# A change to a kernel

A Trainium2 kernel in raw Bass. Each change is traced through the code before it is run; then its result is given, and at the end why.

## The inputs

From the reference program:

~~~python
D_MODEL = 2048
BATCH = 1
SEQ = 256
DEPTH = 2
DEC_BATCH = 8
DEC_SEQ = 8
PAST_LEN = 2048
PAGE_SIZE = 128
N_MIXERS = 2
N_ATTN_LAYERS = (DEPTH + 1) // 2
N_POOL_LAYERS = DEPTH // 2
N_HEADS = 8
HEAD_DIM = D_MODEL // N_HEADS // 2
V_DIM = 2 * HEAD_DIM
N_META = 16
POOL_WINDOWS = (2, 4, 8, 16)
N_POOL_GROUPS = len(POOL_WINDOWS)
POOL_GROUP_DIM = D_MODEL // N_POOL_GROUPS
POOL_STATE = max(POOL_WINDOWS) - 1
D_FF = ((8 * D_MODEL + 3 * 256 - 1) // (3 * 256)) * 256
Q_BLOCK = 128
RMS_EPS = 1e-6
SUBLN_EPS = 1e-5
NEG_INF = -1e30
kernel_name = "hybrid_diffattn_pool_decoder_step"
_drawn_inputs = setup_inputs
def setup_inputs(seed: int = 0) -> dict:
    key = jax.random.key(seed)
    ks = jax.random.split(key, 24)
    n_pages = PAST_LEN // PAGE_SIZE
    n_pool_pages = (DEC_BATCH * n_pages * 5 + 3) // 4
    f32 = jnp.float32
    nrm = lambda k, s, sc: jax.random.normal(k, s, f32) * sc
    page_table = jax.random.permutation(ks[5], n_pool_pages)[:DEC_BATCH * n_pages]
    page_table = page_table.reshape(DEC_BATCH, n_pages).astype(jnp.int32)
    return {
        "x_prompt": nrm(ks[0], (BATCH, SEQ, D_MODEL), 1.0),
        "x_sample": nrm(ks[1], (DEC_BATCH, DEC_SEQ, D_MODEL), 1.0),
        "cache_k": nrm(ks[2], (N_ATTN_LAYERS, n_pool_pages, PAGE_SIZE, 2 * N_HEADS, HEAD_DIM), 1.0),
        "cache_v": nrm(ks[3], (N_ATTN_LAYERS, n_pool_pages, PAGE_SIZE, N_HEADS, V_DIM), 1.0),
        "state_pool": nrm(ks[4], (N_POOL_LAYERS, DEC_BATCH, POOL_STATE, D_MODEL), 1.0),
        "page_table": page_table,
        "meta_tokens": nrm(ks[6], (N_META, D_MODEL), 1.0),
        "mix_norm": 1.0 + nrm(ks[7], (DEPTH, D_MODEL), 0.1),
        "ffn_norm": 1.0 + nrm(ks[8], (DEPTH, D_MODEL), 0.1),
        "final_norm": 1.0 + nrm(ks[9], (D_MODEL,), 0.1),
        "w_qkv": nrm(ks[10], (N_ATTN_LAYERS, D_MODEL, 3 * D_MODEL), D_MODEL ** -0.5),
        "lambda_q1": nrm(ks[11], (N_ATTN_LAYERS, HEAD_DIM), 0.1),
        "lambda_k1": nrm(ks[12], (N_ATTN_LAYERS, HEAD_DIM), 0.1),
        "lambda_q2": nrm(ks[13], (N_ATTN_LAYERS, HEAD_DIM), 0.1),
        "lambda_k2": nrm(ks[14], (N_ATTN_LAYERS, HEAD_DIM), 0.1),
        "subln_gain": 1.0 + nrm(ks[15], (N_ATTN_LAYERS, V_DIM), 0.1),
        "w_o": nrm(ks[16], (N_ATTN_LAYERS, D_MODEL, D_MODEL), D_MODEL ** -0.5),
        "w_pool": nrm(ks[17], (N_POOL_LAYERS, N_POOL_GROUPS, POOL_GROUP_DIM, POOL_GROUP_DIM), POOL_GROUP_DIM ** -0.5),
        "pool_scale": 1.0 + nrm(ks[18], (N_POOL_LAYERS, D_MODEL), 0.1),
        "w_gate_up": nrm(ks[19], (DEPTH, D_MODEL, 2 * D_FF), D_MODEL ** -0.5),
        "w_down": nrm(ks[20], (DEPTH, D_FF, D_MODEL), D_FF ** -0.5),
    }
def setup_inputs(seed=0):
    import zlib
    import numpy as np
    out = dict(_drawn_inputs(seed))
    spreads = {}
    factors = {'lambda_q2': 64.0, 'lambda_k2': 27.384}
    for name, (base, spread) in spreads.items():
        noise = np.random.default_rng([zlib.crc32(name.encode()), seed]).standard_normal(out[name].shape)
        drawn = base * np.exp(spread * noise) if base else spread * noise
        out[name] = __import__('jax').numpy.asarray(drawn.astype(out[name].dtype))
    for name, factor in factors.items():
        out[name] = (out[name] * factor).astype(out[name].dtype)
    return out
~~~

## The kernel

This version passes the check below. Parts that the changes do not touch are left out, as marked.

~~~python
from contextlib import ExitStack
import numpy as np
import concourse.bass as bass
from concourse import mybir
F32 = mybir.dt.float32
F32R = mybir.dt.float32r
I32 = mybir.dt.int32
ALU = mybir.AluOpType
ACT = mybir.ActivationFunctionType
AX = mybir.AxisListType
P = 128
D = 2048
DC = D // P
SEQ, META = 256, 16
NB, NT = 8, 8
TP = META + SEQ
TS = NB * NT
T = TP + TS
ROWS = (128, 128, T - 256)
TAIL = TP - 256
H, DH, VD = 8, 128, 256
SUBS = 2 * H
F = 5632
FC = F // P
PAGE, NPAGE = 128, 16
# ... lines 26 to 31 left out
UNIT = 2048
RAW, SPLIT = 4, 2
BLOCKS = FC // 4
U_Q = 0
U_WO = U_Q + 16
U_F0 = U_WO + 16
U_PG = U_F0 + 12 * BLOCKS
# ... lines 39 to 48 stand in the diff
KV_BLOCKS = 2 * H
KV_RAW, KV_HI = 3, 2
KV_STEPS = 16
def projections():
    chunks, ends = {}, {}
    for h in range(1, H):
        for i in range(2):
            t = KV_STEPS * (h - 1) + 8 * i
# ... lines 57 to 59 left out
    return chunks, ends
KV_AT, KV_END = projections()
# ... lines 62 to 70 stand in the diff
        if first:
            return 4 * NB if i == NEW_SEQ[0] else 5 * NB
        return g - 1
# ... lines 74 to 85 stand in the diff
    return order
PAGE_ORDER = page_order()
IN_STEPS = [x for x in PAGE_ORDER if x[0] != "w"]
# ... lines 89 to 98 stand in the diff
    return out
PAGE_SLOT = page_slots()
# ... lines 101 to 174 left out
        for tile, (at, lo, hi) in enumerate(BAND_AT):
# ... lines 176 to 178 left out
    at, n = {}, 0
    for name, a in constants().items():
        at[name] = (n, n + a.shape[1])
# ... lines 182 to 184 left out
def trunk(nc, x_prompt, x_sample, cache_k, cache_v, state_pool, page_table, meta_tokens, mix_norm, ffn_norm,
# ... lines 186 to 190 left out
    with ctx:
        arena = {"at": nc.sbuf_base}
        def place(name, shape, dt=F32, at=None):
            size = 4
            for n in shape[1:]:
                size *= n
            if at is None:
                at = (arena["at"] + 63) // 64 * 64
                arena["at"] = at + size
            return nc.alloc_sbuf_tensor_at(name, shape, dt, offset=at)
# ... lines 201 to 206 left out
        x_at = region(2 * DC * T * 4)
        xhi = place("xhi", [P, DC, T], F32R, x_at)
        xlo = place("xlo", [P, DC, T], F32R, x_at + DC * T * 4)
        raw = [place(f"raw{i}", [P, UNIT]) for i in range(RAW)]
# ... lines 211 to 217 left out
        io2_tm = place("io2_tm", [P, 3, D], F32, x_at)
# ... lines 219 to 247 left out
        state_tm = place("state_tm", [P, D], F32, band_at + 4 * BAND_W * 4)
        assert 3 * D * 4 + 4 * BAND_W * 4 + D * 4 <= 2 * DC * T * 4
        z = hT_at
        kv_raw = [place(f"kv_raw{i}", [P, 1024], F32, z + i * 4096) for i in range(KV_RAW)]
        kv_lo = [place(f"kv_lo{i}", [P, 1024], F32R, z + i * 4096) for i in range(KV_RAW)]; z += KV_RAW * 4096
# ... lines 253 to 259 stand in the diff
        k_tm = place("k_tm", [P, 3, VD], F32, z); z += 3 * VD * 4
        v_tm = [place(f"v_tm{i}", [P, 2, VD], F32, z + i * 2 * VD * 4) for i in range(2)]; z += 2 * 2 * VD * 4
        vTh = place("vTh", [P, 2, T], F32, z); z += 2 * T * 4
# ... lines 263 to 272 stand in the diff
        sc_new = [place(f"sc_new{i}", [P, ROWS[2]], F32, z + i * ROWS[2] * 4) for i in range(2)]
        z += 2 * ROWS[2] * 4
        assert z <= b_at + DC * T * 4
        z = c_at
        v_new = place("v_new", [P, D], F32, z); z += D * 4
        k_new = place("k_new", [P, SUBS, ROWS[2]], F32, z); z += SUBS * ROWS[2] * 4
# ... lines 279 to 320 left out
        ident, comb, alibi = cs("ident"), cs("comb"), cs("alibi")
# ... lines 322 to 336 left out
        ps = [ctx.enter_context(nc.psum_tensor(f"ps{b}", [P, 512], F32)) for b in range(8)]
# ... lines 338 to 342 left out
        unit_used = [sem(f"unit_used{i}") for i in range(SPLIT)]
        bank_full = [sem(f"bank_full{b}") for b in range(8)]
        bank_free = [sem(f"bank_free{b}") for b in range(8)]
        ident_in, consts_in, gains_in, lams_in, ids_in, bands_in, state_in, back_in = map(
# ... lines 347 to 356 left out
        padded, cleared, sign_step, qp_set, qn_set = map(sem, ("padded", "cleared", "sign_step", "qp_set", "qn_set"))
        kv_full = [sem(f"kv_full{i}") for i in range(KV_RAW)]
        kv_hi_set, kv_split, kv_used, kv_fm, kv_turned, kv_act, kv_dve, kn_set = map(
            sem, ("kv_hi_set", "kv_split", "kv_used", "kv_fm", "kv_turned", "kv_act", "kv_dve", "kn_set"))
        kt_full, kt_act, kt_dve = map(sem, ("kt_full", "kt_act", "kt_dve"))
        s_full, s_out, smax_step, smax, sexp, sums_run, pt_full, pt_out, v_done, o_upd = map(
            sem, ("s_full", "s_out", "smax_step", "smax", "sexp", "sums_run", "pt_full", "pt_out", "v_done", "o_upd"))
        n_full, n_out, nmax_step, nmax, nexp, n_sums, nt_full, nt_out, nv_done, n_upd, n_clear = map(
            sem, ("n_full", "n_out", "nmax_step", "nmax", "nexp", "n_sums", "nt_full", "nt_out", "nv_done", "n_upd",
                  "n_clear"))
# ... lines 367 to 383 left out
        block = ctx.enter_context(nc.Block())
# ... lines 385 to 424 left out
        def tile_of(n):
            h, k = divmod(n, 3)
            qt = 2 - k
            return h, qt, (P, P, TAIL)[qt], (P, 2 * P, TP)[qt], qt + 1
        def tile_at(t, phase):
            for n in range(TILES):
# ... lines 431 to 436 stand in the diff
            return before(phase, bank, full) + k + 1
        @block.sync
        def _(sp):
            def load(src, n, i=0, step=0, dst=None):
                slot, turn = nth(n, RAW, i, step)
                if n >= RAW:
                    half_slot, half_turn = nth(n - RAW, SPLIT, i, step)
                    sp.wait_ge(split_ready[half_slot], half_turn + 1)
                out = raw[slot][:, :] if dst is None else dst(raw[slot])
                sp.dma_start(out, src).then_inc(raw_full[slot], 16)
# ... lines 447 to 452 left out
            xp = x_prompt.rearrange("b t d -> (b t) d")
            xs = x_sample.rearrange("b t d -> (b t) d")
            def rows(dst, at, done):
                sp.dma_start(dst[0:META, 0, at], meta_tokens[:, at]).then_inc(done, 16)
                sp.dma_start(dst[META:P, 0, at], xp[0:P - META, at]).then_inc(done, 16)
                sp.dma_start(dst[:, 1, at], xp[P - META:2 * P - META, at]).then_inc(done, 16)
                sp.dma_start(dst[0:TAIL, 2, at], xp[2 * P - META:SEQ, at]).then_inc(done, 16)
                sp.dma_start(dst[TAIL:ROWS[2], 2, at], xs[:, at]).then_inc(done, 16)
# ... lines 461 to 465 left out
            def kv_load(n):
                block, part = divmod(n, 4)
                col = (1 + block % 2) * D + VD * (block // 2)
                if n >= KV_RAW:
                    sp.wait_ge(kv_used, n - KV_RAW + 1)
# ... lines 471 to 475 left out
            sp.wait_ge(ids_in, 16)
            def page(flat, at):
                n = sp.value_load(page_ids[0:1, at:at + 1], min_val=0, max_val=NPOOLED - 1)
                return flat[bass.ds(n * PAGE, PAGE), :]
            def page_used(n):
                kind, at = IN_STEPS[n]
                if kind == "k":
                    sp.wait_ge(kt_full, 4 * at + 4)
                else:
                    sp.wait_ge(v_done, at + 1)
            n = 0
            for kind, at in PAGE_ORDER:
# ... lines 488 to 490 left out
                slot, _, had = PAGE_SLOT[n]
                if had is not None:
                    page_used(had)
# ... lines 494 to 499 stand in the diff
                sp.dma_start(pages[slot][:, :], src).then_inc(page_full[slot], 16)
                n += 1
            for j in range(RAW):
                page_used(max(n for n in range(len(IN_STEPS)) if PAGE_SLOT[n][0] == j))
                load(cols256(wo, 1024 * (j % 2), 256 * (j // 2)), U_WO + j, dst=as8)
# ... lines 505 to 507 left out
            def ffn(layer, base):
# ... lines 509 to 514 left out
                def down(n, row, i, step):
                    for d in range(4):
                        src = dn[bass.ds(layer * F + row, 512), 512 * d:512 * d + 512]
# ... lines 518 to 533 left out
            for n in range(1, 12, 2):
                b = OUT_BANKS[n]
                sp.wait_ge(bank_free[b], bank_n("out", b, OUT_BANKS[:n].count(b)) + 1)
                sp.dma_start(y_rows(n), y_set(n)).then_inc(y_stored, 16)
            sp.wait_ge(y_stored, 16 * 12)
        @block.gpsimd
        def _(pool):
# ... lines 541 to 545 left out
            def block_rows(block):
# ... lines 547 to 560 left out
                two, last = kv_out(block)
                pool.dma_start(prompt[0:256, col].rearrange("(t p) n -> p t n", p=P), two).then_inc(done, 16)
                pool.dma_start(prompt[256:TP, col], last[0:TAIL, :]).then_inc(done, 16)
                pool.dma_start(sample[:, col], last[TAIL:ROWS[2], :]).then_inc(done, 16)
            def kv_split_lo(n):
                pool.wait_ge(kv_split, n)
# ... lines 567 to 572 stand in the diff
                for n in range(9, 4 * KV_BLOCKS):
                    if KV_FIRST[n - 1] == t:
                        kv_split_lo(n)
                n = tile_at(t, 4)
                if n is not None:
                    pool.wait_ge(pa_ms, n + 1)
# ... lines 579 to 593 stand in the diff
            pool.wait_ge(o_ms, 4)
            pow_half(o_rs_of, o_ms_of, half[:, 0:1]).then_inc(o_rs, 1)
# ... lines 596 to 612 left out
            pool.dma_start(state_tm[0:NB * STATE, :], st).then_inc(state_in, 16)
# ... lines 614 to 616 left out
            pool.dma_start(nps[:, 0:STATE - NT, :], sp3[:, NT:STATE, :]).then_inc(stored, 16)
# ... lines 618 to 623 left out
            pool.tensor_scalar(band[0:ROWS[2], :, at:at + hi - lo], band[0:ROWS[2], :, at:at + hi - lo],
                               row_r[0:ROWS[2], 2:3], None, ALU.mult).then_inc(band_scaled, 1)
# ... lines 626 to 639 left out
        def _(act):
# ... lines 641 to 697 left out
            def kv_split_hi(n):
                act.wait_ge(kv_full[n % KV_RAW], 16 * (n // KV_RAW + 1))
                if n >= KV_HI:
                    act.wait_ge(kv_used, n - KV_HI + 1)
                act.activation(kv_hi[n % KV_HI][:, :], kv_raw[n % KV_RAW][:, :], ACT.Copy).then_inc(kv_hi_set, 1)
            def kv_rows(block):
                h, b = block // 2, 6 if block == 1 else 4
                act.wait_ge(kv_turned, block + 1)
                if block % 2 == 0:
                    act.wait_ge(k_stored, 48 * h)
                elif h >= 2:
                    act.wait_ge(v_stored, 48 * (h - 1))
                    act.wait_ge(pa_out, 3 * (h - 1))
                two, last = kv_out(block)
                act.activation(two[:, :, 0:P], ps[b][:, 0:2 * P].rearrange("p (t x) -> p t x", t=2), ACT.Copy)\
                    .then_inc(kv_act, 1)
# ... lines 714 to 728 stand in the diff
                act.activation(sc[g % 3][:, :], sc[g % 3][:, :], ACT.Exp, bias=neg_max(g), accum_out=part_sum(g))\
                    .then_inc(sexp, 1)
                act.activation(shrink(g), neg_max(state_ahead(g)), ACT.Exp, bias=neg_max(g), scale=-1.0)\
                    .then_inc(sexp, 1)
            def new_exps(n):
                g = 4 * NB + n
                act.wait_ge(nmax, n + 1)
                act.activation(sc_new[n % 2][:, :], sc_new[n % 2][:, :], ACT.Exp, bias=neg_max(g),
                               accum_out=part_sum(g)).then_inc(nexp, 1)
                act.activation(shrink(g), neg_max(state_ahead(g)), ACT.Exp, bias=neg_max(g), scale=-1.0)\
                    .then_inc(nexp, 1)
            def new_probs_out(n):
                act.wait_ge(nt_full, n + 1)
# ... lines 742 to 748 stand in the diff
                if p:
                    act.wait_ge(o_turned, p)
                act.activation(o_n[:, :], ps[5][:, 0:VD], ACT.Square, accum_out=o_ss_of).then_inc(o_ss, 1)
            def out_features(p):
                act.wait_ge(o_turned, p + 1)
                for f in range(2):
                    dst = qT[:, f::2, TP + 2 * NT * p:TP + 2 * NT * p + 2 * NT].rearrange("p h (i q) -> p i h q", i=2)
                    act.activation(dst, ps[5][:, 2 * P + P * f:3 * P + P * f].rearrange("p (i h q) -> p i h q", i=2, q=NT),
                                   ACT.Copy).then_inc(o_out, 1)
            def back_features(c):
                b = 4
                act.wait_ge(bank_full[b], bank_n("hx", b, c, True))
                act.activation(hT[:, c, :], ps[b][:, 0:T], ACT.Copy).then_inc(bank_free[b], 1)
# ... lines 762 to 767 left out
            def tile_turned(n):
                _, _, r, _, nk = tile_of(n)
                act.wait_ge(pa_turned, n + 1)
                for k in range(nk):
                    kk = (P, P, TAIL)[k]
                    act.activation(pa_t[0:kk, k, 0:r], ps[6][0:kk, P * k:P * k + r], ACT.Copy).then_inc(pa_taken, 1)
# ... lines 774 to 778 left out
            def tile_features(n):
                h, qt, r, _, _ = tile_of(n)
                act.wait_ge(pa_back, n + 1)
                act.activation(qT[:, 2 * h:2 * h + 2, P * qt:P * qt + r],
                               ps[6][:, 0:2 * P].rearrange("p (f x) -> p f x", f=2)[:, :, 0:r], ACT.Copy)\
                    .then_inc(pa_done, 1)
            for n in range(9):
                kv_split_hi(n)
# ... lines 787 to 819 stand in the diff
                    out_squares(PAIR_AT[t])
            split_hi(U_WO)
# ... lines 822 to 827 left out
            for c in range(DC):
                act.activation(xhi[:, c, :], qT[:, c, :], ACT.Copy).then_inc(x_hi, 1)
            act.wait_ge(x_ready, DC)
            act.wait_ge(v_stored, 48 * H)
# ... lines 832 to 836 left out
            def ffn(k, phase, base, c0):
                def pair(n, i, step, order, buf, first=False):
# ... lines 839 to 843 left out
                    act.wait_ge(bank_free[1], bank_n(phase, 1, 0) + order + 1)
# ... lines 845 to 848 left out
                    act.wait_ge(hid_f, 2 * (k * 2 * BLOCKS + order) + 2)
                    for e in range(2):
                        act.activation(buf[:, e, c0:T], hid[:, e, c0:T], ACT.Copy).then_inc(hid_hi, 1)
# ... lines 852 to 908 left out
        def _(dve):
# ... lines 910 to 1018 left out
            def kv_features(block):
                h, b = block // 2, 6 if block == 1 else 4
                dve.wait_ge(kv_used, 4 * block + 4)
                if block % 2 == 0 and h >= 2:
                    dve.wait_ge(pa_full, 3 * (h - 1))
                    dve.wait_ge(kn_set, h - 1)
                dst = vTh if block % 2 else kTh[h % 2]
                for e in range(2):
                    dve.tensor_tensor(dst[:, e, :], ps[b + e][:, 0:T], r0[:, :], ALU.mult).then_inc(kv_fm, 1)
            def kv_rows(block):
                h, b = block // 2, 6 if block == 1 else 4
                dve.wait_ge(kv_turned, block + 1)
                if block % 2 == 0:
                    dve.wait_ge(k_stored, 48 * h)
                elif h >= 2:
                    dve.wait_ge(v_stored, 48 * (h - 1))
                    dve.wait_ge(pa_out, 3 * (h - 1))
                two, last = kv_out(block)
                dve.tensor_scalar(two[:, :, P:2 * P], ps[b + 1][:, 0:2 * P].rearrange("p (t x) -> p t x", t=2), 1.0, None,
                                  ALU.mult).then_inc(kv_dve, 1)
                dve.tensor_scalar(last[0:ROWS[2], P:2 * P], ps[b + 1][0:ROWS[2], 2 * P:3 * P], 1.0, None, ALU.mult)\
                    .then_inc(kv_dve, 1)
# ... lines 1041 to 1060 left out
            dve.memset(neg_max(5 * NB), 1e30).then_inc(padded, 1)
# ... lines 1062 to 1066 left out
            kv_rows(0)
            kv_rows(1)
            def queries(i, buf, done):
                for odd in range(2):
                    src = qT[:, odd::2, TP + NT * i:TP + NT * i + NT].rearrange("p (a m) x -> p a m x", m=4)
# ... lines 1072 to 1080 stand in the diff
                dve.wait_ge(s_full, t + 1)
                if g >= 3:
                    dve.wait_ge(pt_full, GROUP * (g - 2))
                at = PAGE * (t % GROUP)
                dve.scalar_tensor_tensor(out=sc[g % 3][:, at:at + PAGE], in0=alibi, scalar=pagestep[:, m:m + 1],
                                         in1=ps[2][:, 0:PAGE], op0=ALU.add, op1=ALU.add).then_inc(s_out, 1)
            def maxima(g):
                dve.wait_ge(s_out, GROUP * (g + 1))
                dve.tensor_reduce(group_max[0], sc[g % 3][:, :], AX.X, ALU.max).then_inc(smax_step, 1)
                dve.wait_ge(smax_step, g + 1)
                dve.scalar_tensor_tensor(out=neg_max(g), in0=group_max[0], scalar=-1.0, in1=neg_max(state_ahead(g)),
                                         op0=ALU.mult, op1=ALU.min).then_inc(smax, 1)
# ... lines 1093 to 1097 left out
            def add_values(g):
                i = g // GROUP
                dve.wait_ge(v_done, GROUP * (g + 1))
                dve.scalar_tensor_tensor(out=o_all[:, i, :], in0=o_all[:, i, :], scalar=shrink(g), in1=ps[3][:, 0:VD],
                                         op0=ALU.mult, op1=ALU.add).then_inc(o_upd, 1)
            def new_scores_out(n):
                dve.wait_ge(n_full, n + 1)
                if n >= 2:
                    dve.wait_ge(nt_full, n - 1)
                i = NEW_SEQ[n]
                dve.tensor_tensor(sc_new[n % 2][:, :], newbias[:, i, :], ps[4][:, 0:ROWS[2]], ALU.add).then_inc(n_out, 1)
                dve.wait_ge(n_out, n + 1)
                dve.tensor_reduce(group_max[1], sc_new[n % 2][:, :], AX.X, ALU.max).then_inc(nmax_step, 1)
# ... lines 1111 to 1114 left out
            def new_sums(n):
                i, g = NEW_SEQ[n], 4 * NB + n
                dve.wait_ge(nexp, 2 * n + 2)
                dve.scalar_tensor_tensor(out=run_sum(i), in0=run_sum(i), scalar=shrink(g), in1=part_sum(g),
                                         op0=ALU.mult, op1=ALU.add).then_inc(n_sums, 1)
            def new_values(n):
                i, g = NEW_SEQ[n], 4 * NB + n
                dve.wait_ge(nv_done, n + 1)
                dve.scalar_tensor_tensor(out=o_all[:, i, :], in0=o_all[:, i, :], scalar=shrink(g), in1=ps[5][:, 0:VD],
                                         op0=ALU.mult, op1=ALU.add).then_inc(n_upd, 1)
            def factors(p):
                for e in range(2):
                    i = 2 * p + e
                    dve.wait_ge(sums_run, 4 * i + 4)
                    dve.wait_ge(n_sums, NEW_SEQ.index(i) + 1)
                    dve.reciprocal(rl[e], run_sum(i)).then_inc(comb_step, 1)
                    dve.wait_ge(comb_step, 4 * p + 2 * e + 1)
                    dve.tensor_tensor(crow[e], rl[e], rowsign, ALU.mult).then_inc(comb_step, 1)
                    dve.wait_ge(comb_step, 4 * p + 2 * e + 2)
                    if p:
                        dve.wait_ge(o_full, p)
                    at = H * NT * e
                    dve.tensor_scalar(combs[e][:, at:at + H * NT], comb, crow[e], None, ALU.mult).then_inc(comb_set, 1)
# ... lines 1138 to 1176 left out
                dve.scalar_tensor_tensor(out=pa_o[0:r, :], in0=ps[7][0:r, 0:VD], scalar=prs[0:r, :],
                                         in1=subln[0:r, :], op0=ALU.mult, op1=ALU.mult).then_inc(pa_nrm, 1)
# ... lines 1179 to 1201 stand in the diff
                    out_normed(PAIR_AT[t - 1])
                if t % GROUP == 1 and 0 <= t // GROUP - 1 < PAGES // GROUP:
                    add_sums(t // GROUP - 1)
                if t % NPAGE == 2 and t // NPAGE + 1 in range(2, NB):
                    dve.wait_ge(s_full, NPAGE * (t // NPAGE))
                    queries(t // NPAGE + 1, (t // NPAGE + 1) % 2, qp_set)
                if tile_at(t, 1) is not None:
# ... lines 1209 to 1236 stand in the diff
            split_lo(U_WO)
            dve.wait_ge(pa_done, TILES)
# ... lines 1239 to 1243 left out
            dve.wait_ge(v_stored, 48 * H)
            for c in (DC - 2, DC - 1):
                dve.wait_ge(*back_done(c))
            def o_evac(i, j):
# ... lines 1248 to 1250 left out
                for e in range(2):
                    b = 2 * (j // 2) + e
                    h = hT[:, 4 * i + 2 * (j // 2) + e, :]
                    dve.wait_ge(unit_used[t], kt + 2)
# ... lines 1255 to 1262 left out
            def ffn(k, phase, base, c0):
# ... lines 1264 to 1292 left out
                def down(n, i, step, order):
                    for d in range(4):
                        last = order == BLOCKS - 1
# ... lines 1296 to 1366 left out
        def _(pe):
# ... lines 1368 to 1410 left out
            def fm_block(n, i, step, banks, ready, c0, x=(xhi, xlo), between=None):
                for half_ in range(2):
                    t = unit_ready(n + half_, i, step)
                    for c in range(8):
                        cc = 8 * half_ + c
# ... lines 1416 to 1459 left out
            def project(block, cc):
# ... lines 1461 to 1477 left out
            def turn_block(block):
                b = 6 if block == 1 else 4
                src = vTh if block % 2 else kTh[block // 2 % 2]
                pe.wait_ge(kv_fm, 2 * block + 2)
                for e in range(2):
                    for t in range(3):
                        r = ROWS[t]
                        mm = pe.transpose(ps[b + e][0:r, P * t:P * t + P], src[:, e, P * t:P * t + r], ident)
                mm.then_inc(kv_turned, 1)
# ... lines 1487 to 1493 left out
            def page_in(kind, at):
                slot, turn, _ = PAGE_SLOT[PAGE_LOAD[kind, at]]
                pe.wait_ge(page_full[slot], 16 * (turn + 1))
                return pages[slot]
            def turn_keys(t, half_):
                src = page_in("k", t)
                for g in (2 * half_, 2 * half_ + 1):
                    pe.wait_ge(kt_dve if g % 2 else kt_act, 2 * t + half_)
                    for e in range(4):
                        c = 4 * g + e
                        mm = pe.transpose(ps[g % 2][:, P * e:P * e + P], src[:, P * c:P * c + P], ident)
                    mm.then_inc(kt_full, 1)
# ... lines 1506 to 1509 left out
            def scores(t):
                i, m = divmod(t, NPAGE)
                pe.wait_ge(kt_act, 2 * t + 2)
                pe.wait_ge(kt_dve, 2 * t + 2)
                if m == 0:
# ... lines 1515 to 1539 stand in the diff
                    pe.wait_ge(o_upd, v // GROUP)
                src = page_in("v", v)
                for h in range(H):
                    a, b = divmod(h, 4)
                    mm = pe.matmul(ps[3][32 * b:32 * b + 32, 0:VD], aT_strip(aT[v % 4], h), src[:, VD * h:VD * h + VD],
                                   start=(v % GROUP == 0 and a == 0), stop=(v % GROUP == GROUP - 1 and a == 1),
                                   skip_group_check=True)
                mm.then_inc(v_done, 1)
            def new_scores(n):
                pe.wait_ge(qn_set, 2 * n + 2)
                if n == 0:
                    pe.wait_ge(kn_set, H)
# ... lines 1552 to 1571 stand in the diff
                    pe.wait_ge(n_upd, n)
                for h in range(H):
                    a, b = divmod(h, 4)
                    mm = pe.matmul(ps[5][32 * b:32 * b + 32, 0:VD], aT_strip(aT_new, h)[0:ROWS[2]],
                                   v_new[0:ROWS[2], VD * h:VD * h + VD], start=(a == 0), stop=(a == 1),
                                   skip_group_check=True)
                mm.then_inc(nv_done, 1)
            def join_halves(p):
                pe.wait_ge(comb_set, 2 * p + 2)
                pe.wait_ge(n_upd, NB)
                for e in range(2):
                    i = 2 * p + e
                    pe.wait_ge(o_upd, GROUP * (i + 1))
                    pe.wait_ge(n_upd, NEW_SEQ.index(i) + 1)
# ... lines 1586 to 1590 left out
            def turn_out(p):
                pe.wait_ge(o_nrm, p + 1)
                for f in range(2):
                    mm = pe.transpose(ps[5][:, 2 * P + P * f:3 * P + P * f], o_n[:, P * f:P * f + P], ident)
                mm.then_inc(o_turned, 1)
            def turn_back(c):
# ... lines 1597 to 1604 stand in the diff
                    mm = pe.transpose(ps[b][:, P * t:P * t + r], io2_tm[0:r, t, P * c:P * c + P], ident[0:r, 0:r])
                mm.then_inc(bank_full[b], 1)
# ... lines 1607 to 1623 left out
            def tile_values(n):
                h, _, r, _, nk = tile_of(n)
                pe.wait_ge(pa_taken, sum(tile_of(i)[4] for i in range(n + 1)))
# ... lines 1627 to 1632 left out
            def tile_back(n):
                _, _, r, _, _ = tile_of(n)
                pe.wait_ge(pa_nrm, n + 1)
# ... lines 1636 to 1670 stand in the diff
                    join_halves(PAIR_AT[t])
                if tile_at(t, 0) is not None:
# ... lines 1673 to 1678 stand in the diff
            def ffn(k, phase, base, c0, after):
                w = T - c0
                x = (yhi, ylo) if k == 0 else (xhi, xlo)
                def ready(cc):
                    pe.wait_ge(norm_ready, ready_n(2 * k + 1, cc))
# ... lines 1684 to 1694 left out
                def down(n, i, step, order, a, after=None):
                    if after is None:
                        pe.wait_ge(hid_ready, 4 * (k * BLOCKS + order) + 4)
                    else:
                        pe.wait_ge(hid_ready, 4 * (k * BLOCKS + order) + 2)
                    for d in range(4):
                        t = unit_ready(n + d, i, step)
                        if after is not None and d == 0:
# ... lines 1703 to 1706 left out
                            pe.wait_ge(hid_ready, 4 * (k * BLOCKS + order) + 4)
                            for e in range(4):
                                for c in range(2, 4):
                                    mm = down_part_of(t, e, c, a)
                                mm.then_inc(down_part if e < 3 else unit_used[t], 1)
# ... lines 1712 to 1783 left out
def kernel(**inputs):
# ... lines 1785 to 1793 left out
    for name, a in data.items():
        a = _np.ascontiguousarray(a)
        arrays[f"in_{name}_dram"] = a
        args.append(nc.dram_tensor(f"in_{name}_dram", a.shape, _mybir.dt.from_np(a.dtype), kind="ExternalInput").ap())
    for i, shape in enumerate(_OUTS):
        args.append(nc.dram_tensor(f"out_{i}_dram", shape, _mybir.dt.float32, kind="ExternalOutput").ap())
# ... lines 1800 to 1802 left out
~~~

## The check

Each version is built for the chip and then run in the instruction-level simulator with its race detector on. The run must end, and the outputs must be finite and agree with the reference within bounds. A version can fail by a data race, a semaphore race, a deadlock, NaN or inf, wrong values, a read of memory that it has not written, or a refusal by the build. The simulator fills memory that was never written with NaN and refuses most reads of bytes that still belong to an earlier tile.

## Change 1, to the kernel above

~~~diff
--- before.py
+++ after.py
@@ -39,10 +39,17 @@
 U_F1 = U_PG + 4
 U_END = U_F1 + 12 * BLOCKS
 PAGES = NB * NPAGE
-SLOTS = 6
+SLOTS = 7
 GROUP = 4
 TURN_LAG, VALUE_LAG = 5, 6
-STEPS = PAGES + VALUE_LAG
+STEPS = PAGES + 2
+def turned_in(t):
+    first = [v for v in (t - TURN_LAG,) if 0 <= v < PAGES - GROUP]
+    return first + (list(range(PAGES - GROUP, PAGES)) if t == STEPS - 1 else [])
+def valued_in(t):
+    if t < PAGES:
+        return [v for v in (t - VALUE_LAG,) if v >= 0]
+    return [PAGES - VALUE_LAG, PAGES - VALUE_LAG + 1] if t == PAGES else list(range(PAGES - GROUP, PAGES))
 TILES = 3 * H
 PHASES = 5
 PA0 = 1
@@ -62,9 +69,10 @@
 KV_FIRST = {4 * block + c // 4: t for t, work in reversed(KV_AT.items()) for block, c in reversed(work)}
 KV_LAST = {4 * block + c // 4: t for t, work in KV_AT.items() for block, c in work}
 NEW_SEQ = (7, 0, 1, 2, 3, 4, 5, 6)
-NEW_AT = {114 + n: n for n in range(NB)}
-PAIR_AT = {124 + 2 * p: p for p in range(3)}
-HX0 = 124
+NEW_AT = {113 + n: n for n in range(NB)}
+PAIR_AT = {122 + 2 * p: p for p in range(3)}
+HX0 = 122
+BACK_AT = (113, 114, 115, 116, 118)
 def state_ahead(g):
     if g < 4 * NB:
         i, first = g // 4, g % 4 == 0
@@ -74,12 +82,11 @@
     i = NEW_SEQ[g - 4 * NB]
     return 5 * NB if i == NEW_SEQ[0] else 4 * i + 3
 def page_order():
-    order = [("k", n) for n in range(4)] + [("w", n) for n in range(3, 11)]
+    order = [("k", n) for n in range(4)] + [("w", n) for n in range(3, 11)] + [("k", 4)]
     for t in range(STEPS):
-        if 4 <= t + 1 < PAGES:
-            order.append(("k", t + 1))
-        if 0 <= t - VALUE_LAG:
-            order.append(("v", t - VALUE_LAG))
+        if 5 <= t < PAGES:
+            order.append(("k", t))
+        order.extend(("v", v) for v in valued_in(t))
         for n in range(11, 4 * KV_BLOCKS):
             if KV_LAST[n - 3] + 2 == t:
                 order.append(("w", n))
@@ -89,10 +96,10 @@
 PAGE_LOAD = {what: n for n, what in enumerate(IN_STEPS)}
 MORE_FROM = PAGE_LOAD["k", KV_STEPS * (H - 1) + 4]
 def page_slots():
-    last, turns, out = {i: None for i in range(4)}, {i: 0 for i in range(SLOTS)}, []
+    last, turns, out = {i: None for i in range(5)}, {i: 0 for i in range(SLOTS)}, []
     for n in range(len(IN_STEPS)):
         if n == MORE_FROM:
-            last.update({4: None, 5: None})
+            last.update({5: None, 6: None})
         slot = min(last, key=lambda i: -1 if last[i] is None else last[i])
         out.append((slot, turns[slot], last[slot]))
         last[slot], turns[slot] = n, turns[slot] + 1
@@ -253,7 +260,7 @@
         kv_hi = [place(f"kv_hi{i}", [P, 1024], F32R, z + i * 4096) for i in range(KV_HI)]; z += KV_HI * 4096
         assert z <= hT_at + DC * T * 4
         aT_new = place("aT_new", [P, 2, 144], F32, hT_at)
-        pages = raw + [place(f"page{i}", [P, UNIT], F32, x_at + 3 * D * 4 + i * UNIT * 4) for i in range(2)]
+        late = [place(f"page{5 + i}", [P, UNIT], F32, x_at + 3 * D * 4 + i * UNIT * 4) for i in range(2)]
         assert 3 * D * 4 + 2 * UNIT * 4 <= 2 * DC * T * 4
         z = halves_at
         kTh = [place(f"kTh{i}", [P, 2, T], F32, z + i * 2 * T * 4) for i in range(2)]; z += 2 * 2 * T * 4
@@ -263,10 +270,11 @@
         pa_s = place("pa_s", [P, 2, TP], F32, z); z += 2 * TP * 4
         pa_t = place("pa_t", [P, 3, P], F32, z); z += 3 * P * 4
         aT = [place(f"aT{i}", [P, 2, 144], F32, z + i * 288 * 4) for i in range(4)]; z += 4 * 288 * 4
-        keyT1 = place("keyT1", [P, UNIT], F32, z); z += UNIT * 4
+        page4 = place("page4", [P, UNIT], F32, z); z += UNIT * 4
         assert z <= halves_at + SPLIT * 2 * UNIT * 4
+        pages = raw + [page4] + late
         z = b_at
-        keyT = [place("keyT0", [P, UNIT], F32, z), keyT1]; z += UNIT * 4
+        keyT = place("keyT", [P, UNIT], F32, z); z += UNIT * 4
         sc = [place(f"sc{i}", [P, GROUP * PAGE], F32, z + i * GROUP * PAGE * 4) for i in range(3)]
         z += 3 * GROUP * PAGE * 4
         qp = [place(f"qp{i}", [P, SUBS * (32 + 2)], F32, z + i * 2176) for i in range(3)]; z += 3 * 2176
@@ -431,6 +439,8 @@
                 if KV_STEPS * (n // 3) + PA0 + PHASES * (n % 3) + phase == t:
                     return n
             return None
+        def probs_at(v):
+            return 2 * P if v < PAGES - GROUP else P * (v % GROUP)
         def nth(n, ring, i=0, step=0):
             return n % ring, n // ring + (step // ring) * i
         def bank_n(phase, bank, k, full=False):
@@ -494,6 +504,8 @@
                 elif slot < RAW:
                     half_slot, half_turn = nth(U_Q + 12 + slot, SPLIT)
                     sp.wait_ge(split_ready[half_slot], half_turn + 1)
+                elif slot == RAW:
+                    sp.wait_ge(unit_used[1], 9)
                 else:
                     sp.wait_ge(kv_used, 4 * KV_BLOCKS)
                 src = page(kflat, at) if kind == "k" else page(vflat, at)
@@ -567,6 +579,15 @@
                 pool.wait_ge(kv_hi_set, n + 1)
                 pool.tensor_tensor(kv_lo[n % KV_RAW][:, :], kv_raw[n % KV_RAW][:, :],
                                    kv_hi[n % KV_HI][:, :].bitcast(F32), ALU.subtract).then_inc(kv_split, 1)
+            def row_back(n):
+                xp = x_prompt.rearrange("b t d -> (b t) d")
+                xs = x_sample.rearrange("b t d -> (b t) d")
+                dst, src = ((io2_tm[0:META, 0, :], meta_tokens), (io2_tm[META:P, 0, :], xp[0:P - META, :]),
+                            (io2_tm[:, 1, :], xp[P - META:2 * P - META, :]),
+                            (io2_tm[0:TAIL, 2, :], xp[2 * P - META:SEQ, :]), (io2_tm[TAIL:ROWS[2], 2, :], xs))[n]
+                if n == 0:
+                    pool.wait_ge(kv_used, 4 * KV_BLOCKS)
+                pool.dma_start(dst, src).then_inc(back_in, 16)
             block_rows(0)
             block_rows(1)
             for t in range(STEPS + 2):
@@ -579,15 +600,8 @@
                     pow_half(prs, pms, half[:, 0:1]).then_inc(pa_rs, 1)
                 if t in KV_END:
                     block_rows(KV_END[t])
-                if t == KV_STEPS * (H - 1) + 1:
-                    pool.wait_ge(kv_used, 4 * KV_BLOCKS)
-                    xp = x_prompt.rearrange("b t d -> (b t) d")
-                    xs = x_sample.rearrange("b t d -> (b t) d")
-                    pool.dma_start(io2_tm[0:META, 0, :], meta_tokens).then_inc(back_in, 16)
-                    pool.dma_start(io2_tm[META:P, 0, :], xp[0:P - META, :]).then_inc(back_in, 16)
-                    pool.dma_start(io2_tm[:, 1, :], xp[P - META:2 * P - META, :]).then_inc(back_in, 16)
-                    pool.dma_start(io2_tm[0:TAIL, 2, :], xp[2 * P - META:SEQ, :]).then_inc(back_in, 16)
-                    pool.dma_start(io2_tm[TAIL:ROWS[2], 2, :], xs).then_inc(back_in, 16)
+                if t in BACK_AT:
+                    row_back(BACK_AT.index(t))
                 if t - 1 in PAIR_AT:
                     pool.wait_ge(o_ms, PAIR_AT[t - 1] + 1)
                     pow_half(o_rs_of, o_ms_of, half[:, 0:1]).then_inc(o_rs, 1)
@@ -714,15 +728,16 @@
                 act.activation(last[0:ROWS[2], 0:P], ps[b][0:ROWS[2], 2 * P:3 * P], ACT.Copy).then_inc(kv_act, 1)
             def keys_out(t, g):
                 act.wait_ge(kt_full, 4 * t + g + 1)
-                if t >= 2:
-                    act.wait_ge(s_full, t - 1)
-                act.activation(keyT[t % 2][:, 512 * g:512 * g + 512], ps[g % 2][:, :], ACT.Copy)\
+                if t:
+                    act.wait_ge(s_full, t)
+                act.activation(keyT[:, 512 * g:512 * g + 512], ps[g % 2][:, :], ACT.Copy)\
                     .then_inc(kt_act, 1)
             def probs_out(v):
-                act.wait_ge(pt_full, v + 1)
+                act.wait_ge(pt_full, v + 1 if v < PAGES - GROUP else PAGES)
                 if v >= 4:
                     act.wait_ge(v_done, v - 3)
-                src = ps[2][:, 2 * P:3 * P].rearrange("p (m a x) -> p a m x", a=2, x=2 * NT)
+                at = probs_at(v)
+                src = ps[2][:, at:at + P].rearrange("p (m a x) -> p a m x", a=2, x=2 * NT)
                 act.activation(aT_of(aT[v % 4]), src, ACT.Copy).then_inc(pt_out, 1)
             def exps(g):
                 act.wait_ge(smax, g + 1)
@@ -742,7 +757,7 @@
                 act.wait_ge(n_clear, 1)
                 if n:
                     act.wait_ge(nv_done, n)
-                src = ps[2][0:ROWS[2], 3 * P:4 * P].rearrange("p (m a x) -> p a m x", a=2, x=2 * NT)
+                src = ps[4][0:ROWS[2], P:2 * P].rearrange("p (m a x) -> p a m x", a=2, x=2 * NT)
                 act.activation(aT_of(aT_new)[0:ROWS[2]], src, ACT.Copy).then_inc(nt_out, 1)
             def out_squares(p):
                 act.wait_ge(o_full, p + 1)
@@ -787,33 +802,38 @@
             kv_rows(0)
             kv_rows(1)
             act.wait_ge(cleared, 5)
-            for t in range(-1, STEPS):
-                if t + 1 < PAGES:
-                    keys_out(t + 1, 0)
+            for t in range(STEPS):
+                if t < PAGES:
+                    keys_out(t, 0)
+                if t - 1 in NEW_AT:
+                    new_exps(NEW_AT[t - 1])
+                if t in KV_END:
+                    kv_rows(KV_END[t])
                 if tile_at(t, 4) is not None:
                     tile_squares(tile_at(t, 4))
-                if t + 1 < PAGES:
-                    keys_out(t + 1, 2)
-                if t in KV_END:
-                    kv_rows(KV_END[t])
-                for n in range(9, 4 * KV_BLOCKS):
-                    if KV_FIRST[n - 1] == t:
-                        kv_split_hi(n)
+                if t < PAGES:
+                    keys_out(t, 2)
                 if tile_at(t, 3) is not None:
                     tile_turned(tile_at(t, 3))
                 if tile_at(t, 5) is not None:
                     tile_features(tile_at(t, 5))
+                for v in turned_in(t):
+                    if v < PAGES - GROUP:
+                        probs_out(v)
+                if t - 1 in NEW_AT:
+                    new_probs_out(NEW_AT[t - 1])
+                for n in range(9, 4 * KV_BLOCKS):
+                    if KV_FIRST[n - 1] == t:
+                        kv_split_hi(n)
                 if t - 2 in PAIR_AT:
                     out_features(PAIR_AT[t - 2])
                 if HX0 <= t < HX0 + 8:
                     back_features(2 * (t - HX0))
                 if t % GROUP == 0 and 0 < t <= PAGES:
                     exps(t // GROUP - 1)
-                if 0 <= t - TURN_LAG < PAGES:
-                    probs_out(t - TURN_LAG)
-                if t - 1 in NEW_AT:
-                    new_exps(NEW_AT[t - 1])
-                    new_probs_out(NEW_AT[t - 1])
+                for v in turned_in(t):
+                    if v >= PAGES - GROUP:
+                        probs_out(v)
                 if tile_at(t, 1) is not None:
                     tile_exps(tile_at(t, 1))
                 if t in PAIR_AT:
@@ -1072,9 +1092,9 @@
                     dve.tensor_scalar(qp_of(buf, odd), src, 1.0, None, ALU.mult).then_inc(done, 1)
             def keys_out(t, g):
                 dve.wait_ge(kt_full, 4 * t + g + 1)
-                if t >= 2:
-                    dve.wait_ge(s_full, t - 1)
-                dve.tensor_scalar(keyT[t % 2][:, 512 * g:512 * g + 512], ps[g % 2][:, :], 1.0, None, ALU.mult)\
+                if t:
+                    dve.wait_ge(s_full, t)
+                dve.tensor_scalar(keyT[:, 512 * g:512 * g + 512], ps[g % 2][:, :], 1.0, None, ALU.mult)\
                     .then_inc(kt_dve, 1)
             def scores_out(t):
                 g, m = t // GROUP, t % NPAGE
@@ -1179,23 +1199,25 @@
             queries(0, 0, qp_set)
             queries(1, 1, qp_set)
             dve.wait_ge(cleared, 5)
-            for t in range(-1, STEPS):
-                if t + 1 < PAGES:
-                    keys_out(t + 1, 1)
+            for t in range(STEPS):
+                if t in KV_END:
+                    kv_features(KV_END[t])
+                if t < PAGES:
+                    keys_out(t, 1)
+                if t in NEW_AT:
+                    if NEW_AT[t]:
+                        dve.wait_ge(n_full, NEW_AT[t])
+                    queries(NEW_SEQ[NEW_AT[t]], 2, qn_set)
+                if t in KV_END:
+                    kv_rows(KV_END[t])
                 if tile_at(t, 5) is not None:
                     tile_normed(tile_at(t, 5))
-                if t in KV_END:
-                    kv_features(KV_END[t])
                 if t - 1 in PAIR_AT:
                     out_means(PAIR_AT[t - 1])
-                if t + 1 < PAGES:
-                    keys_out(t + 1, 3)
-                if 0 <= t < PAGES:
-                    scores_out(t)
-                if t in KV_END:
-                    kv_rows(KV_END[t])
-                if 0 <= t < PAGES and t % GROUP == GROUP - 1:
-                    maxima(t // GROUP)
+                if t < PAGES:
+                    keys_out(t, 3)
+                if t - 1 in NEW_AT:
+                    new_sums(NEW_AT[t - 1])
                 if tile_at(t, 4) is not None:
                     tile_means(tile_at(t, 4))
                 if t - 1 in PAIR_AT:
@@ -1209,28 +1231,27 @@
                     tile_bias(tile_at(t, 1))
                 if tile_at(t, 2) is not None:
                     tile_join(tile_at(t, 2))
+                if t in PAIR_AT:
+                    factors(PAIR_AT[t])
                 if HX0 <= t < HX0 + 8:
                     back_features(2 * (t - HX0) + 1)
-                if t - VALUE_LAG >= 0 and (t - VALUE_LAG) % GROUP == GROUP - 1:
-                    add_values((t - VALUE_LAG) // GROUP)
                 if t == min(NEW_AT) - 1:
                     dve.wait_ge(kv_used, 4 * KV_BLOCKS)
                     dve.memset(aT_new[:, :, :], 0.0).then_inc(n_clear, 1)
                     for e in range(2):
                         dve.memset(combs[e][:, :], 0.0).then_inc(padded, 1)
                     dve.wait_ge(padded, 8)
-                if t + 1 in NEW_AT:
-                    if NEW_AT[t + 1]:
-                        dve.wait_ge(n_full, NEW_AT[t + 1])
-                    queries(NEW_SEQ[NEW_AT[t + 1]], 2, qn_set)
-                if t - 2 in NEW_AT:
-                    new_values(NEW_AT[t - 2])
+                if t < PAGES:
+                    scores_out(t)
+                if t < PAGES and t % GROUP == GROUP - 1:
+                    maxima(t // GROUP)
                 if t in NEW_AT:
                     new_scores_out(NEW_AT[t])
+                for v in valued_in(t):
+                    if v % GROUP == GROUP - 1:
+                        add_values(v // GROUP)
                 if t - 1 in NEW_AT:
-                    new_sums(NEW_AT[t - 1])
-                if t in PAIR_AT:
-                    factors(PAIR_AT[t])
+                    new_values(NEW_AT[t - 1])
             factors(3)
             out_means(3)
             out_normed(3)
@@ -1515,25 +1536,23 @@
                     pe.wait_ge(qp_set, 2 * i + 2)
                 if t:
                     pe.wait_ge(s_out, t)
-                if t - TURN_LAG > 0:
-                    pe.wait_ge(pt_out, t - TURN_LAG)
-                turned = sum(at + 1 < t for at in NEW_AT)
-                if turned:
-                    pe.wait_ge(nt_out, turned)
+                if 0 <= t - TURN_LAG < PAGES - GROUP:
+                    pe.wait_ge(pt_out, t - TURN_LAG + 1)
                 for b, a, j in score_strips():
                     at = 128 * a + 32 * b
                     mm = pe.matmul(ps[2][32 * b:32 * b + 32, 0:PAGE], qp[i % 2][:, at:at + 32],
-                                   keyT[t % 2][:, P * j:P * j + P], start=(a == 0), stop=(a == 3),
+                                   keyT[:, P * j:P * j + P], start=(a == 0), stop=(a == 3),
                                    skip_group_check=True)
                 mm.then_inc(s_full, 1)
             def turn_probs(v):
                 g = v // GROUP
                 pe.wait_ge(sexp, 2 * g + 2)
-                pe.wait_ge(s_out, min(v + TURN_LAG, PAGES - 1) + 1)
+                pe.wait_ge(s_out, min(v + TURN_LAG, PAGES))
                 if v:
-                    pe.wait_ge(pt_out, v)
+                    pe.wait_ge(pt_out, min(v, PAGES - GROUP))
                 at = PAGE * (v % GROUP)
-                pe.transpose(ps[2][:, 2 * P:3 * P], sc[g % 3][:, at:at + PAGE], ident).then_inc(pt_full, 1)
+                to = probs_at(v)
+                pe.transpose(ps[2][:, to:to + P], sc[g % 3][:, at:at + PAGE], ident).then_inc(pt_full, 1)
             def values(v):
                 pe.wait_ge(pt_out, v + 1)
                 if v % GROUP == 0 and v:
@@ -1552,20 +1571,15 @@
                     pe.wait_ge(kv_act, 2 * KV_BLOCKS)
                     pe.wait_ge(kv_dve, 2 * KV_BLOCKS)
                 else:
-                    pe.wait_ge(n_out, n)
+                    pe.wait_ge(nt_out, n)
                 for b, a, j in score_strips():
                     at = 128 * a + 32 * b
                     mm = pe.matmul(ps[4][32 * b:32 * b + 32, 0:ROWS[2]], qp[2][:, at:at + 32], k_new[:, j, :],
                                    start=(a == 0), stop=(a == 3), skip_group_check=True)
                 mm.then_inc(n_full, 1)
-            def at_of_new(n):
-                return min(NEW_AT) + n
             def turn_new_probs(n):
                 pe.wait_ge(nexp, 2 * n + 2)
-                pe.wait_ge(s_out, min(at_of_new(n) + 2, PAGES))
-                if n:
-                    pe.wait_ge(nt_out, n)
-                pe.transpose(ps[2][0:ROWS[2], 3 * P:4 * P], sc_new[n % 2][:, :], ident).then_inc(nt_full, 1)
+                pe.transpose(ps[4][0:ROWS[2], P:2 * P], sc_new[n % 2][:, :], ident).then_inc(nt_full, 1)
             def new_values(n):
                 pe.wait_ge(nt_out, n + 1)
                 if n:
@@ -1597,8 +1611,7 @@
                 b = 4
                 if c == 0:
                     pe.wait_ge(back_in, 80)
-                    pe.wait_ge(n_out, NB)
-                    pe.wait_ge(n_upd, NB)
+                    pe.wait_ge(nt_out, NB)
                 take("hx", b, c)
                 for t in range(3):
                     r = ROWS[t]
@@ -1636,35 +1649,27 @@
                 for e in range(2):
                     mm = pe.transpose(ps[6][:, P * e:P * e + r], pa_o[0:r, P * e:P * e + P], ident[0:r, 0:r])
                 mm.then_inc(pa_back, 1)
-            for t in range(-1, STEPS):
-                if t + 1 < PAGES:
-                    turn_keys(t + 1, 0)
-                if 0 <= t < PAGES:
-                    scores(t)
+            for t in range(STEPS):
+                work = list(KV_AT.get(t, ()))
+                if t < PAGES:
+                    turn_keys(t, 0)
+                if t in KV_END:
+                    turn_block(KV_END[t])
+                elif work:
+                    project(*work.pop(0))
+                if tile_at(t, 5) is not None:
+                    tile_back(tile_at(t, 5))
                 if tile_at(t, 3) is not None:
                     tile_turn(tile_at(t, 3))
-                if tile_at(t, 5) is not None:
-                    tile_back(tile_at(t, 5))
                 if HX0 <= t < HX0 + 8:
                     turn_back(2 * (t - HX0))
-                if t + 1 < PAGES:
-                    turn_keys(t + 1, 1)
-                if t in KV_END:
-                    turn_block(KV_END[t])
-                if t - VALUE_LAG >= 0:
-                    values(t - VALUE_LAG)
-                if t - 2 in NEW_AT:
-                    new_values(NEW_AT[t - 2])
-                for block, cc in KV_AT.get(t, ()):
-                    project(block, cc)
-                if 0 <= t - TURN_LAG < PAGES:
-                    turn_probs(t - TURN_LAG)
+                if t < PAGES:
+                    turn_keys(t, 1)
+                for v in turned_in(t):
+                    if v < PAGES - GROUP:
+                        turn_probs(v)
                 if t - 1 in NEW_AT:
                     turn_new_probs(NEW_AT[t - 1])
-                if t in NEW_AT:
-                    new_scores(NEW_AT[t])
-                if HX0 <= t < HX0 + 8:
-                    turn_back(2 * (t - HX0) + 1)
                 if t - 1 in PAIR_AT:
                     turn_out(PAIR_AT[t - 1])
                 if t in PAIR_AT:
@@ -1673,6 +1678,21 @@
                     tile_scores(tile_at(t, 0))
                 if tile_at(t, 3) is not None:
                     tile_values(tile_at(t, 3))
+                if HX0 <= t < HX0 + 8:
+                    turn_back(2 * (t - HX0) + 1)
+                for block, cc in work:
+                    project(block, cc)
+                if t < PAGES:
+                    scores(t)
+                for v in turned_in(t):
+                    if v >= PAGES - GROUP:
+                        turn_probs(v)
+                for v in valued_in(t):
+                    values(v)
+                if t - 1 in NEW_AT:
+                    new_values(NEW_AT[t - 1])
+                if t in NEW_AT:
+                    new_scores(NEW_AT[t])
             join_halves(3)
             turn_out(3)
             fm_phase(U_WO, "wo", lambda cc: pe.wait_ge(x_ready, cc + 1))
~~~

### Trace

1. The hunks in order.
 - Constants: `SLOTS` 7, `STEPS` 130, `turned_in`/`valued_in`.
 - `NEW_AT` 113..120, `PAIR_AT` 122/124/126, `HX0` 122, `BACK_AT`.
 - `page_order`, `page_slots`: five early slots, then 5 and 6.
 - SBUF: `late` pages; `page4` in the place of `keyT1`; one `keyT`.
 - `probs_at`: columns of `ps[2]`. SP: first use of slot 4 waits `unit_used[1], 9`.
 - Pool: `row_back`, one DMA per step.
 - ACT and DVE: `s_full` waits for the single `keyT`, the tail of `probs_out`, new probabilities in `ps[4][:, 128:256]`, loops reordered.
 - PE: waits in `scores`, `turn_probs`, `new_scores`, `turn_back`; loop reordered.

2. Ranges. `turned_in`: t=5 gives 0, t=128 gives 123, t=129 gives 124..127. `valued_in`: t=6 gives 0, t=127 gives 121, t=128 gives 122 and 123, t=129 gives 124..127. Each page occurs once. `add_sums(31)` falls at t=129, `exps(31)` at t=128, and `back_features` runs 122..129 for 16 chunks. All fit in 130 steps.

3. Space. `halves_at` offsets: kTh 5376, k_tm to 8448, v_tm to 12544, vTh to 15232, pa_s to 17408, pa_t to 18944, aT to 23552, `page4` to 31744, limit 32768. The other regions shrink or stay.

4. Single `keyT`. Can page t overwrite keys still being scored? Both `keys_out` wait `s_full, t`, so scores(t-1) has finished. Can that lock? PE issues scores(t-1) at the end of step t-1, before `turn_keys(t, 0)`. `scores(t)` needs `kt_act` and `kt_dve` at 2t+2, and `turn_keys(t, 1)` needs only 2t+1. At t=0 nothing is awaited. This closes.

5. Bank `ps[2]`, middle trip t=50. `turn_probs(45)` waits `s_out` 50, so DVE has read scores 0..49, and `pt_out` 45. `scores(50)` waits `s_out` 50 and `pt_out` 46, so ACT has left the bank. `probs_out(45)` waits `v_done` 42, which PE issued in step 47. No collision and no cycle.

6. Bank `ps[2]`, last trip. `turn_probs(124..127)` write columns 0, 128, 256, 384 after `s_out` 128 and `pt_out` 124. ACT reads none until `pt_full` 128, so PE writes meet no reader. `probs_out(127)` needs `v_done` 124, meaning values 0..123, issued at t=128. `values(124)` needs `o_upd` 31, from `add_values(30)`, which DVE runs at t=128. This closes.

7. `sc[g%3]`: `scores_out` waits `pt_full` 4(g-2), at t=4g the pages through 4g-9; PE has already issued through 4g-5. `turn_probs(4g)` at t=4g+5 needs `exps(g)`, placed at t=4g+4. This closes.

8. Page ring. k0..k4 take slots 0..4; afterwards load n waits for the use of n-5. v0 waits for k2, v1 for k4: always earlier steps. k116 opens slots 5 and 6 after `kv_used` 64; with `KV_STEPS * (H - 1)` = 112 the last projections precede step 112. Near the end v127 waits for k127. No cycle.

9. `page4` and `unit_used[1], 9`. Does the count arrive in time? Units 0..15 give slot 1 eight uses by plain count. The passing `o_evac` line `dve.wait_ge(unit_used[t], kt + 2)` fits one extra increment per slot before WO: turn 8 ends at 10 rather than 9. That agrees with 9 after the Q phase, but the increments stand in lines left out. If the extra came only with WO, SP would stop at k4. The bytes 23552..31744 lie within the last half, that of slot 1. MATMULs start and complete in program order, as the Trainium skill states under TensorE, so the later unit covers the earlier. The printed lines show no fault.

10. `page4` at the end. ACT and DVE rewrite the halves for U_WO+1 only after the loop. DVE's `add_values(31)` waits `v_done` 128, and ACT's `out_squares(3)` depends on `join_halves(3)`, issued after all values. This closes for those orders.

11. New rows, n=0 at t=113. DVE `queries` raises `qn_set` early; `new_scores(0)` waits `kn_set` 8, `kv_act` 32 and `kv_dve` 32, which frees `ps[4]`. At t=114 ACT `new_exps`, then PE's transpose into `ps[4][0:80, 128:256]`. Has DVE left that bank? `nexp` follows `nmax`, which follows the read under `n_out`. `new_scores(1)` waits `nt_out` 1, so ACT has left too. The removed `n_out` wait is implied. `new_values(0)` needs `nt_out` 1, and `new_probs_out` needs `nv_done` n, from an earlier step.

12. Softmax chain. Sequence 7 goes first: state 32 is set at t=113, `maxima(28)` runs at t=115. `new_sums(0)` at 114 precedes `add_sums(28)` at 117; `new_values(0)` at 114 precedes `add_values(28)` at 121. For n=7 (sequence 6) group 27 is added at t=117 and `new_values(7)` runs at 121. `values(112)` waits `o_upd` 28, so the `v_done` 116 taken at 121 orders the two DVE updates.

13. `aT_new` lies at `hT_at`, where `back_features(0)` writes. The `n_upd, NB` wait was removed; does ACT overwrite `aT_new` under `new_values(7)`? PE issues `new_values(7)` at t=121 and `turn_back(0)` at t=122, and PE completes in program order. ACT waits the `bank_full[4]` of that transpose, so the reads have ended. `nt_out` 8 clears `ps[4]` of ACT, and by implication of DVE. `aT_new` is cleared at t=112 after `kv_used` 64; `n_clear` guards its first use.

14. Cross-engine order inside a step. `turn_block` needs `kv_features`, now first in DVE's step, waiting on earlier projections. `tile_back` needs `tile_normed`, which follows only `keys_out(t, 1)` and `kv_rows`, both served by PE's preceding work. `kv_split_hi` may need a projection in `work`; PE reaches it after `tile_values`, whose `pa_taken` comes from ACT before the split. Odd `turn_back` needs ACT's even `back_features`, which follows `probs_out(t-5)`, already served. `join_halves(0)` at 122 needs `factors(0)` in the same DVE step, before `scores_out`. No cycle is found; waits inside `project` and the left-out part of `join_halves` are not visible.

15. `io2_tm`: the first `row_back` waits `kv_used` 64, then Pool issues the rest in order; `turn_back(0)` waits `back_in` 80, five times 16, the full count. The late pages begin after its 3*D*4 bytes. This closes.

16. Weighing. No printed line leads to a race, a stale read or a lock. The riskiest new access is SP's write of `page4`, closed by `sp.wait_ge(unit_used[1], 9)` if the extra increment precedes the loop, as `kt + 2` suggests. If it does not, the failure would be a deadlock. The forecast is a pass.

Verdict before the run: it passes the check (chance of passing: 77 in 100).

### Result

The version passed the check. It also gave the right result on a Trainium2 chip.

## Why change 1 passed

A near version failed with a data race:

~~~text
PsumBankConflict: PSUM bank conflict (core 0): Activation READ(ps2) and the earlier PE WRITE(ps2) both use PSUM bank 2, partitions 0-31, and nothing orders them: the earlier instruction is PE instruction #8124 and engine Activation is only synchronized with PE instructions through #8121.
Prior Instruction I-24318 :  PE Matmult wait:S[pt_out]>=124 out=[dt.float32@ps2_set+384:[[512, 128], [1, 128]]] in=[dt.float32@cst_129_set:[[1802, 128], [1, 128]], dt.float32@sc1_117_set+384:[[512, 128], [1, 128]]] start_tensor_calc=True stop_tensor_calc=True is_transpose=True tile_size=(128, 128) tile_position=(0, 0)  update:S[pt_full]++1
[cut]
~~~

From that version to this one:

~~~diff
--- before.py
+++ after.py
@@ -734,5 +734,5 @@
                     .then_inc(kt_act, 1)
             def probs_out(v):
-                act.wait_ge(pt_full, v + 1)
+                act.wait_ge(pt_full, v + 1 if v < PAGES - GROUP else PAGES)
                 if v >= 4:
                     act.wait_ge(v_done, v - 3)
~~~

The easiest place to break is bank 2 in the last trip. `probs_at` spreads pages 124 to 127 over columns 0, 128, 256 and 384 of `ps[2]`, and `pe.wait_ge(pt_out, min(v, PAGES - GROUP))` caps PE's wait at 124. PE therefore issues four transposes into one bank without waiting for ACT between them.

Each transpose adds one to `pt_full`. With `act.wait_ge(pt_full, v + 1)`, ACT starts copying page 124 at `pt_full` 125 while PE may still be writing pages 125 to 127 into the same bank. The near version's message shows this: the PE write is to `ps2_set+384`, the columns of page 127, under `pt_out` 124, while ACT is ordered with PE only through #8121 and the write is #8124, three instructions later. That fits ACT's read for page 124.

The passing line, `v + 1 if v < PAGES - GROUP else PAGES`, makes ACT wait for 128, so all four writes have ended before the first read. Disjoint columns do not help: the Trainium skill's PSUM page says a different address in the same bank and quadrant still collides. In the kernel before the change, `if v: pe.wait_ge(pt_out, v)` kept each transpose behind the previous copy.

The trace in hindsight. The forecast was right. Step 6 decided it: it took the four columns, the cap of `pt_out` at 124 and the raised wait, "ACT reads none until `pt_full` 128", which is the line the near version lacks. Step 16 nevertheless ranked the `page4` write as riskiest and left bank 2 out.

No step's conclusion is found false. One premise of step 14 is: `tile_normed` does not follow only `keys_out(t, 1)` and `kv_rows`, since `kv_features` and, at t=118, `queries` also stand before it in DVE's step; that `queries` waits `n_full` 5, from PE's step 117, so the order still closes. Step 9 rested on left-out lines for `unit_used[1], 9`, inferring an extra increment from `kt + 2`; the pass settles that the count is reached and that no race was reported there. Step 14 left waits in `project` and `join_halves` unseen; the pass shows no deadlock.

To carry over. When several PE writes into different columns of one PSUM bank are batched without waiting for the reader, check that the reader's first wait counts the last write of the batch, not only its own.
